# A change to a kernel

A Trainium2 kernel in raw Bass. Each change is traced through the code before it is run; then its result is given, and at the end why.

## The inputs

From the reference program:

~~~python
D_MODEL = 1024
BATCH = 1
SEQ = 128
DEPTH = 1
DEC_BATCH = 1
DEC_SEQ = 512
PAST_LEN = 128
GRID_W = 64
EPS = 1e-6
FOURIER_GROUPS = 8
FOURIER_GROUP_DIM = 128
FOURIER_DIM = FOURIER_GROUPS * FOURIER_GROUP_DIM
D_INNER = 2 * D_MODEL
HEAD_DIM = 64
N_HEADS = D_INNER // HEAD_DIM
N_GROUPS = 4
HEADS_PER_GROUP = N_HEADS // N_GROUPS
D_STATE = 128
GN = N_GROUPS * D_STATE
CONV_DIM = D_INNER + 2 * GN
CONV_W = 5
CHUNK = 128
COL_Z = FOURIER_DIM
COL_XBC = COL_Z + D_INNER
COL_DT = COL_XBC + CONV_DIM
COL_GATE = COL_DT + 2 * N_HEADS
D_IN_PROJ = COL_GATE + 2 * D_MODEL
PEER_HEADS = 8
N_KEYS = 128
N_EXPERTS = N_KEYS * N_KEYS
D_KEY = 256
HALF_KEY = D_KEY // 2
TOPK = 16
TOKEN_BLOCK = 128
kernel_name = 'hybrid_fnet_ssd_peer_diffusion_step'
_drawn_inputs = setup_inputs
def setup_inputs(seed: int = 0) -> dict:
    key = jax.random.key(seed)
    ks = jax.random.split(key, 32)
    f32 = jnp.float32
    nrm = lambda k, shape, s: jax.random.normal(k, shape, f32) * s
    dt0 = jnp.exp(jax.random.uniform(ks[14], (DEPTH, 2, N_HEADS), f32, np.log(1e-3), np.log(1e-1)))
    return {
        'x_prompt': nrm(ks[0], (BATCH, SEQ, D_MODEL), 1.0),
        'x_sample': nrm(ks[1], (DEC_BATCH, DEC_SEQ, D_MODEL), 1.0),
        'state_ssd': nrm(ks[2], (DEC_BATCH, DEPTH, 2, N_HEADS, HEAD_DIM, D_STATE), 0.1),
        'c': nrm(ks[3], (DEC_BATCH, D_MODEL), 1.0),
        'c_ctx': nrm(ks[4], (D_MODEL,), 1.0),
        'w_ada': nrm(ks[5], (DEPTH, D_MODEL, 6 * D_MODEL), 0.3 * D_MODEL ** -0.5),
        'b_ada': nrm(ks[6], (DEPTH, 6 * D_MODEL), 0.02),
        'norm_mix_pre': 1.0 + nrm(ks[7], (DEPTH, D_MODEL), 0.02),
        'norm_mix_post': 1.0 + nrm(ks[8], (DEPTH, D_MODEL), 0.02),
        'norm_ffn_pre': 1.0 + nrm(ks[9], (DEPTH, D_MODEL), 0.02),
        'norm_ffn_post': 1.0 + nrm(ks[10], (DEPTH, D_MODEL), 0.02),
        'w_in': nrm(ks[11], (DEPTH, D_MODEL, D_IN_PROJ), D_MODEL ** -0.5),
        'w_conv': nrm(ks[12], (DEPTH, CONV_W, CONV_DIM), CONV_W ** -0.5),
        'b_conv': nrm(ks[13], (DEPTH, CONV_DIM), 0.02),
        'a_log': jnp.log(jax.random.uniform(ks[15], (DEPTH, 2, N_HEADS), f32, 1.0, 16.0)),
        'dt_bias': dt0 + jnp.log(-jnp.expm1(-dt0)),
        'd_skip': 1.0 + nrm(ks[16], (DEPTH, 2, N_HEADS), 0.1),
        'ssd_norm': 1.0 + nrm(ks[17], (DEPTH, D_INNER), 0.02),
        'w_fourier': nrm(ks[18], (DEPTH, FOURIER_DIM, D_MODEL), FOURIER_DIM ** -0.5),
        'w_ssd_out': nrm(ks[19], (DEPTH, D_INNER, D_MODEL), D_INNER ** -0.5),
        'w_out': nrm(ks[20], (DEPTH, D_MODEL, D_MODEL), D_MODEL ** -0.5),
        'peer_query': nrm(ks[21], (DEPTH, D_MODEL, PEER_HEADS * D_KEY), D_MODEL ** -0.5),
        'peer_sub_keys': nrm(ks[22], (DEPTH, PEER_HEADS, 2, N_KEYS, HALF_KEY), HALF_KEY ** -0.5),
        'peer_u': nrm(ks[23], (DEPTH, N_EXPERTS, D_MODEL), D_MODEL ** -0.5),
        'peer_v': nrm(ks[24], (DEPTH, N_EXPERTS, D_MODEL), D_MODEL ** -0.5),
    }
def setup_inputs(seed=0):
    import zlib
    import numpy as np
    out = dict(_drawn_inputs(seed))
    spreads = {}
    factors = {'state_ssd': 3.555,
     'norm_mix_post': 4.766,
     'norm_ffn_post': 8.0,
     'd_skip': 2.868,
     'ssd_norm': 4.597}
    for name, (base, spread) in spreads.items():
        noise = np.random.default_rng([zlib.crc32(name.encode()), seed]).standard_normal(out[name].shape)
        drawn = base * np.exp(spread * noise) if base else spread * noise
        out[name] = __import__('jax').numpy.asarray(drawn.astype(out[name].dtype))
    for name, factor in factors.items():
        out[name] = (out[name] * factor).astype(out[name].dtype)
    return out
~~~

## The kernel

This version passes the check below. Parts that the changes do not touch are left out, as marked.

~~~python
from contextlib import ExitStack, contextmanager
import numpy as np
import concourse.bass as bass
from concourse import mybir
from concourse.bass import ds
F32 = mybir.dt.float32
BF16 = mybir.dt.bfloat16
U32 = mybir.dt.uint32
I32 = mybir.dt.int32
ACT = mybir.ActivationFunctionType
ALU = mybir.AluOpType
AX = mybir.AxisListType
P = 128
D = 1024
# ... lines 15 to 18 left out
HEADS, HD, NG = 32, 64, 4
# ... lines 20 to 22 left out
TAPS = 5
# ... lines 24 to 28 left out
PH, TOPK, NKEY = 8, 16, 128
# ... lines 30 to 79 left out
def unit_user(n):
    half, pair = (n % 4, n // 4) if n < 8 else divmod(n, 2)
# ... lines 82 to 85 left out
LEAD = 20
CSTEPS = PH * TOPK + LEAD
WITH = {"FO1": (2, 2, 2, 2), "GA0": (2, 2, 2, 2), "GA1": (2, 2, 2, 2), "Z0": (2, 2, 2, 2), "Z1": (2, 2, 2, 2),
        "Z2": (2, 2, 2, 2), "Z3": (2, 2, 2, 2), "GB0": (3, 3, 3, 3), "SO0": (2, 2, 2, 2), "SO1": (2, 2, 2, 2),
        "GB1": (3, 3, 3, 3), "SO2": (2, 2, 2, 2), "SO3": (2, 2, 2, 2), "WO0": (1, 1, 1, 1), "WO1": (1, 1, 1, 1)}
TOPS_AT = {2: (2, 3), 14: (4, 5), 26: (6, 7)}
def gates_before():
    at, done, s = {}, 0, 0
    places = [(name, i) for name in WITH if name[:2] != "WO" for i in range(4)]
    for name, i in places + [(name, i) for i in range(4) for name in ("WO0", "WO1")]:
        at[name, i] = []
        while done >= TOPK * (s + 1):
            at[name, i].append(s)
# ... lines 99 to 101 left out
GATES, GATES_DONE, STEPS_DONE = gates_before()
PICKS = PH * TOPK
APART, WHOLE = (1, 2), (3, 4)
GATHERED = 3 * PICKS
APART_LEAD = 40
V_ROWS, U_ROWS, LATE_ROWS = (0, 1, 2, 3), (4, 5, 6, 7), (6, 7, 8, 9)
def row_slot(kind, k):
    j = k - PICKS
    if kind == "u":
# ... lines 111 to 113 left out
    late = k - (GATHERED - APART_LEAD)
    return V_ROWS[k % 4] if late < 0 else (V_ROWS + LATE_ROWS)[late % 8]
ROW_ORDER = ([row for j in range(PICKS + LEAD) for row in [("u", j)] * (j < PICKS) + [("v", j - LEAD)] * (j >= LEAD)]
             + [row for j in range(2 * PICKS + APART_LEAD)
                for row in [("u", PICKS + j)] * (j < 2 * PICKS) + [("v", PICKS + j - APART_LEAD)] * (j >= APART_LEAD)])
def turns(slots):
    seen, number, before = {}, [], []
    for k, slot in enumerate(slots):
        before.append(seen.get(slot, (0, None))[1])
        seen[slot] = (seen.get(slot, (0, None))[0] + 1, k)
        number.append(seen[slot][0])
    return number, before
ROW_TURN, ROW_BEFORE = turns([row_slot(kind, k) for kind, k in ROW_ORDER])
ROW_NUMBER = {row: n for n, row in enumerate(ROW_ORDER)}
ASTEPS = 2 * PICKS + APART_LEAD
CTX_BESIDE = (5, 5, 5, 5, 0, 0, 0, 0)
APART_BESIDE = (0, 0, 0, 0, 8, 8, 8, 8)
APART_TOP_BESIDE = {2: (0, 1), 6: (2, 3)}
# ... lines 132 to 137 left out
FEATURES = 6
# ... lines 139 to 142 left out
HALF = NKEY // 2
# ... lines 144 to 146 left out
BLOCKS = ([("u", i) for i in FIRST_ORDER]
# ... lines 148 to 150 left out
B_TURN, B_BEFORE = turns(B_SLOT)
B_NUMBER = {blk: n for n, blk in enumerate(BLOCKS)}
U_ORDER = FIRST_ORDER + [HALF + i for i in SECOND_ORDER]
S_NUMBER = {i: n for n, i in enumerate(U_ORDER)}
def after_step(n):
    return 16 * n + 24
START_1 = sum(APART_BESIDE) + APART_EARLY
# ... lines 158 to 163 stand in the diff
    for n in range(2 * PH):
        step = after_step(n)
        if step + 8 < START_1:
            where = ("first", GATES_FIRST[n])
        elif step < START_BETWEEN:
            where = ("build", max(0, step - START_1) * UNITS // sum(APART_BUILD))
# ... lines 170 to 173 left out
        at.setdefault(where, []).append(PH + n)
# ... lines 175 to 179 left out
def mults_at():
    at = {}
    for n in range(HALF):
        at.setdefault(START_BETWEEN + (MULT_LAG + n) * APART_BETWEEN // HALF, []).append(n)
# ... lines 184 to 187 left out
NORM_STEP = max(PICKS + APART_LEAD, START_LAST)
NORM_TOPS = PH + min(pair[0] for j, pair in APART_TOP_AT.items() if j > NORM_STEP)
# ... lines 190 to 192 left out
COPY_AT = {u + 1: i for u, i in BESIDE.items()}
# ... lines 194 to 213 left out
class Chain:
    def __init__(self, eng, sem):
        self.eng, self.sem, self.n, self.marks = eng, sem, 0, 0
    def __call__(self, ins, wait=None):
        ins.then_inc(self.sem, 1)
        self.n, self.marks = self.n + 1, self.marks + 1
        if wait:
            wait(self.eng, self.sem, self.n)
        else:
            self.eng.wait_ge(self.sem, self.n)
    @contextmanager
    def loop(self, count, steps):
        start, before = self.n, self.marks
        with self.eng.Fori(0, count) as i:
            self.n = i * steps + start
            yield i
            assert self.marks - before == steps, (self.marks - before, steps)
        self.n, self.marks = start + count * steps, before + count * steps
def layer_kernel(nc, a, outs):
    y_out, st_out = outs
    with ExitStack() as ctx:
        def sb(name, shape, dt=F32):
            return ctx.enter_context(nc.sbuf_tensor(name, shape, dt))
        def sem(name):
            return ctx.enter_context(nc.semaphore(name))
        bank = [ctx.enter_context(nc.psum_tensor(f"bank{i}", [P, 512], F32)) for i in range(8)]
# ... lines 240 to 247 stand in the diff
        mod = sb("mod", [P, 48, 2])
# ... lines 249 to 262 stand in the diff
        def at(kb, n):
            o = int(kb * KB)
            assert o + n <= 200 * KB, (kb, n)
            return arena[:, o:o + n]
        tab = at(189, 7 * NT * 64).rearrange("p (i t h) -> p i t h", i=7, t=NT)
        dt_, dA, ncs, ecs, ecd, dtd, tmp = (tab[:, i] for i in range(7))
        wdt = at(197.75, KT * 64).rearrange("p (k h) -> p k h", k=KT)
        hT = at(0, KT * TOK).rearrange("p (k t) -> p k t", k=KT)
        ring = [at(20 + 16 * s, 16 * KB) for s in range(2)]
# ... lines 272 to 345 left out
        def row(kind, t):
            return rows[kind][1 if t else 0]
# ... lines 348 to 351 left out
        tables_c = [at(125.75 + 0.5 * i, PICKS) for i in range(3)]
        tables_a = [at(kb, 2 * PICKS) for kb in (198, 199, 108)]
        ij_w = [at(kb, 2 * PICKS).rearrange("p (t n) -> p t n", t=2) for kb in (139.25, 140.25)]
        ij_all = at(139.25, 4 * PICKS).rearrange("p (g n) -> p g n", g=4)
        d_w = at(109, 2 * PICKS).rearrange("p (t n) -> p t n", t=2)
        turned_w = at(131.25, 2 * P)
        features = at(132.25, FEATURES * P).bitcast(BF16).rearrange("p (t f k) -> p t f k", t=2, f=FEATURES)
        squares = at(135.25, 4 * PICKS)
# ... lines 360 to 368 left out
        def entries(which, n, count=1):
            first = PICKS
            got = tables_c[which][:, n:n + count] if n < first else tables_a[which][:, n - first:n - first + count]
            return got.bitcast(I32) if which == 0 else got
        IDX, DTAB, WTAB = range(3)
        scratch = at(118, 6 * KB)
        sw2 = at(118, 256).rearrange("p (h n) -> p h n", h=2)
        cands, cand2 = at(119, 512), at(121, 256)
        small = at(124, 12 * 32).rearrange("p (i n) -> p i n", i=12)
        four = at(122, 4 * 64).rearrange("p (i n) -> p i n", i=4)
        v16s, i16s, tijs, picks = four[:, 0], four[:, 1].bitcast(U32), four[:, 2].bitcast(U32), four[:, 3]
# ... lines 380 to 385 stand in the diff
        pstat = small[:, 10].rearrange("p (w i) -> p w i", w=8)
        esum_a, sums_w = small[:, 11, TOPK:], small[:, 8, TOPK:]
        iota = shp[:, 6, :]
        S = {}
        def s(name):
            if name not in S:
                S[name] = sem(name)
            return S[name]
        NAMES = ("consts_in cond_in cond_rows_in cond_rows_ready x_in pos_in w_free ada_free ada_dots ada_dots_2 cond_rows_2_in cond_rows_2_ready dtT_full dtT_out tr_act tm_full tm_free tr_full tr_free cond_ready ada_rows ada_done coef_ready "
                 "identb_ready x_ready ssq1 var1 std1 xn_ready wdt_in dt_full nega v_ready softp dA_ready cs_full "
                 "tmc_ready exps_ready tabs_ready ch_full ch_free conv_done silu_done cb_full cb_done h0_in "
                 "xd_ready st_full st_free cst_out eb_ready dAg_ready e_full e_done m_done yo_full y_full csb_ready csT_full csT_ready "
# ... lines 398 to 404 stand in the diff
        w_in = [sem("w_slot0_in"), sem("w_slot1_in")]
        ada_in = [sem(f"ada_slot{i}_in") for i in range(4)]
        dot_in = [sem(f"dot_slot{i}_in") for i in range(DOT_SLOTS)]
        dot_2_in = [sem(f"late_dot_slot{i}_in") for i in range(DOT_SLOTS)]
        row_in = [sem(f"row_slot{i}_in") for i in range(10)]
        staged_out = [sem(f"staged_slot{i}_out") for i in range(2)]
        gates_sem = [sem(f"gates_slot{i}_in") for i in range(2)]
        b_in = [sem(f"block_slot{i}_in") for i in range(NSLOT)]
        features_far = nc.dram_tensor("features_far", (P, 2, FEATURES, P), BF16).ap()
# ... lines 414 to 416 left out
        CONSTS = ["shp", "sel", "ada_b", "norms", "ssd_norm", "conv_w", "conv_b", "a_log", "dt_bias", "d_skip"]
# ... lines 418 to 420 left out
                eng.sem_inc(s("waited"), 1)
        @block.sync
        def _(sp):
# ... lines 424 to 432 left out
            for dst, name in ((shp, "shp"), (sel, "sel"), (adab, "ada_b"), (norms, "norms"), (ssdn, "ssd_norm"),
                              (convw, "conv_w"), (convb, "conv_b")):
                sp.dma_start(dst[:], a[name]).then_inc(s("consts_in"), 16)
            for i, name in enumerate(("a_log", "dt_bias", "d_skip")):
                sp.dma_start(hrow[:, i, :], a[name].partition_broadcast(P)).then_inc(s("consts_in"), 16)
# ... lines 438 to 533 left out
            def block_free(n):
                before = B_BEFORE[n]
# ... lines 536 to 539 left out
                kind, i = BLOCKS[before]
# ... lines 541 to 544 left out
            def load_block(n):
                kind, i = BLOCKS[n]
# ... lines 547 to 553 left out
            sp.wait_ge(s("features_done"), 1)
            sp.dma_start(features_far, features).then_inc(s("features_far"), 16)
            half_rhs = IN_TABLE * P // 2
            sp.wait_ge(s("s_full"), max(n + 1 for n in range(HALF) if B_SLOT[n] == 5))
            sp.dma_start(at(40, half_rhs)[0:CODE_ROWS], a["code"][:, 0:half_rhs]).then_inc(s("code_in"), 16)
            sp.wait_ge(s("topk_done"), PH + 6)
            sp.dma_start(at(143.25, half_rhs)[0:CODE_ROWS], a["code"][:, half_rhs:2 * half_rhs]).then_inc(s("code_in"), 16)
            sp.dma_start(at(139.25, half_rhs)[CODE_ROWS - 2:CODE_ROWS], a["code"][CODE_ROWS - 2:, 2 * half_rhs:]).then_inc(s("code_in"), 16)
            sp.wait_ge(s("features_far"), 16)
            by_token = features_far.rearrange("(m g) t f k -> f g t m k", g=IN_TABLE)
            for f in range(FEATURES):
                sp.dma_start(code_lhs[IN_TABLE * f:IN_TABLE * f + IN_TABLE].rearrange("g (t m) k -> g t m k", t=2),
                             by_token[f]).then_inc(s("code_in"), 16)
# ... lines 567 to 576 left out
            sp.wait_ge(s("out_done"), 16 * NT)
            sp.wait_ge(s("cst_out"), NG * 32 + 16)
        @block.tensor
        def _(pe):
# ... lines 581 to 928 left out
            def scores(h):
                for pair in range(2):
                    pe.wait_ge(s("fq_out"), query_unit(2 * h + 1, pair) + 1)
                    if h >= 2:
                        pe.wait_ge(s("fs_out"), 2 * (h - 2) + pair + 1)
# ... lines 934 to 957 left out
            def s_block(i):
                n, number = S_NUMBER[i], B_NUMBER["u", i]
                pe.wait_ge(b_in[B_SLOT[number]], 16 * B_TURN[number])
# ... lines 961 to 966 left out
            def turn_tables():
                pe.wait_ge(s("gw_done"), 1)
                for t in range(2):
                    last = nc.tensor.transpose(bank[7][:, t * P:(t + 1) * P], d_w[:, t, :], ident)
                last.then_inc(s("tw_full"), 1)
            def compare_unit(u):
                if u >= 2:
                    pe.wait_ge(s("hots_done"), u - 1)
# ... lines 975 to 978 left out
                last.then_inc(s("d_full"), 1)
            def build_unit(u):
                pe.wait_ge(s("hots_done"), u + 1)
# ... lines 982 to 987 left out
            def v_block(i):
                number = B_NUMBER["v", i]
                pe.wait_ge(b_in[B_SLOT[number]], 16 * B_TURN[number])
# ... lines 991 to 998 left out
            pe.wait_ge(s("fs_out"), 2 * PH)
# ... lines 1000 to 1002 left out
            pe.wait_ge(s("code_in"), 16 * (3 + FEATURES))
# ... lines 1004 to 1006 left out
            pe.wait_ge(s("tw_out"), 1)
# ... lines 1008 to 1019 left out
        def _(act):
# ... lines 1021 to 1053 left out
            A(hrow[:, 0, :], hrow[:, 0, :], ACT.Exp).then_inc(s("nega"), 1)
# ... lines 1055 to 1136 left out
            def square(n, src, col, dst=None):
                if n >= 3:
                    act.wait_ge(s("sq_done"), n - 2)
                A(dump[n % 2] if dst is None else dst, src, ACT.Square, accum_out=stat[:, col:col + 1]).then_inc(s("sq_done"), 1)
# ... lines 1141 to 1152 left out
            def take_gb(who, name, before):
                for i, t in enumerate(TILES[who]):
                    between(who, name, i)
                    if before:
                        act.wait_ge(s("gt_used"), G[who, before] + i + 1)
# ... lines 1158 to 1167 left out
            def gates(item):
                act.wait_ge(s("u_used"), (item + 1) * TOPK)
# ... lines 1170 to 1174 left out
                if item:
                    act.wait_ge(s("w_done"), item)
                A(ex, entries(DTAB, item * TOPK, TOPK), ACT.Exp, accum_out=esum)
                A(ge, dots[item % 2], ACT.Gelu_apprx_tanh).then_inc(s("ge_done"), 1)
# ... lines 1179 to 1196 left out
            def take_rows(u, kinds, who):
                for kind in kinds:
                    for h in range(2):
                        act.wait_ge(s("row_full"), u + 1)
                        A(rows[kind][who][:, 512 * h:512 * h + 512], bank[6 + h][:, :], ACT.Copy).then_inc(s("row_free"), 1)
# ... lines 1202 to 1278 left out
            act.wait_ge(s("topk_done"), PH)
# ... lines 1280 to 1326 left out
            def tile_norm(n, src, out):
                ch(A(out, src, ACT.Square, accum_out=pstat[:, n, 0:1]))
                A(pstat[:, n, 1:2], pstat[:, n, 0:1], ACT.Sqrt, bias=eps[:], scale=1.0 / D).then_inc(s("pv_done"), 1)
            yv = y_out.rearrange("(t p) c -> p t c", p=P)
            def store(t, turn):
                act.wait_ge(s("out_ready"), turn)
                nc.scalar.dma_start(yv[:, t, :], x1(t)).then_inc(s("out_done"), 16)
# ... lines 1334 to 1349 left out
            def take_s(n, i):
# ... lines 1351 to 1353 left out
                elif i == 32:
                    act.wait_ge(s("topw_done"), 2 * PH)
                elif i == 48:
                    act.wait_ge(s("u_used"), PICKS + 30)
                A(Aw[:, i % HALF, :], bank[4 + n % 2][:, 0:2 * P], ACT.Gelu_apprx_tanh).then_inc(s("s_out"), 1)
            for n, i in enumerate(FIRST_ORDER):
                take_s(n, i)
                if n == 8:
                    act.wait_ge(s("vc_used"), PICKS)
# ... lines 1363 to 1365 left out
                if n == 31:
                    act.wait_ge(s("topw_done"), 2 * PH)
# ... lines 1368 to 1370 left out
                    A(d_w, d_w, ACT.Exp).then_inc(s("ew_done"), 1)
                    act.wait_ge(s("squares_done"), 1)
                    A(by_index[:, :, :, 1, :], squares.rearrange("p (w t k) -> p w t k", w=2, t=2), ACT.Copy).then_inc(s("high_done"), 1)
                for item in APART_GATES.get(("first", n), []):
                    gates(item)
            act.wait_ge(s("tw_full"), 1)
            act.wait_ge(s("features_far"), 16)
            A(turned_w, bank[7][:, 0:2 * P], ACT.Copy).then_inc(s("tw_out"), 1)
            act.wait_ge(s("tw_out"), 1)
# ... lines 1380 to 1387 left out
            def hots(u):
                act.wait_ge(s("d_full"), u + 1)
# ... lines 1390 to 1395 left out
                A(hot_j[u % HOTS], of_j[:, :], ACT.Relu).then_inc(s("hots_done"), 1)
            for u in range(HOTS):
                hots(u)
            for u in range(UNITS):
# ... lines 1400 to 1402 left out
                for item in APART_GATES.get(("build", u), []):
                    gates(item)
            for n, i in enumerate(SECOND_ORDER):
                take_s(HALF + n, HALF + i)
                for item in APART_GATES.get(("between", n), []):
                    gates(item)
            for n, item in enumerate(APART_GATES.get(("last",), [])):
                gates(item)
                if n == 0:
                    act.wait_ge(s("vc_used"), 2 * PICKS)
                    act.wait_ge(s("topk_done"), NORM_TOPS)
# ... lines 1414 to 1416 left out
            act.wait_ge(s("av_done"), NKEY)
            act.wait_ge(s("topk_done"), 3 * PH)
            for t in range(2):
# ... lines 1420 to 1424 left out
                A(pstat[:, 3 + t, 1:2], pstat[:, 3 + t, 0:1], ACT.Identity, bias=pstat[:, 3 + t, 2:3]).then_inc(s("pv_done"), 1)
            for t in range(2):
                act.wait_ge(s("pv_done"), 3 + t)
                A(pstat[:, 3 + t, 3:4], pstat[:, 3 + t, 1:2], ACT.Sqrt, bias=eps[:], scale=1.0 / D).then_inc(s("pv_done"), 1)
            store(3, 3)
            store(4, 4)
            act.wait_ge(s("vc_used"), 3 * PICKS)
# ... lines 1432 to 1435 left out
        def _(pool):
            TT = nc.gpsimd.tensor_tensor
# ... lines 1438 to 1442 left out
            with pool.Fori(0, NG) as g:
# ... lines 1444 to 1446 left out
                for k, (d, c) in enumerate(STATES):
                    if k < 4:
                        wait_alone(pool, s("tr_free"), g * XB_UNITS + T_XB + TURN.index(c) + 1)
                    TT(xd[:, k, :].rearrange("p (r w) -> p r w", r=HG), x8[c],
                       dtd[:, c, ds(g * HG + 32 * d, HG)].unsqueeze(2).broadcast_to([P, HG, HD]),
                       ALU.mult).then_inc(s("xd_ready"), 1)
                def decay_dt(u):
                    c, hq = divmod(u, 2)
                    wait_alone(pool, s("e_done"), g * 20 + 2 * u + 2)
                    eb = Ee[:, 2 * (u % 2) + 1]
                    TT(eb, eb, dt_[:, c, ds(g * HG + 32 + 4 * hq, 4)].unsqueeze(2).broadcast_to([P, 4, P]),
                       ALU.mult).then_inc(s("eb_ready"), 1)
                def x_skip(c):
                    wait_alone(pool, s("y_free"), g * NT + c + 1)
                    TT(xD.rearrange("p (r w) -> p r w", r=HG), x8[c],
                       dsum[:, ds(g * HG, HG)].unsqueeze(2).broadcast_to([P, HG, HD]),
# ... lines 1463 to 1470 left out
            for n, m in enumerate(LATE_DOTS):
                if n >= DOT_SLOTS:
                    pool.wait_ge(s("ada_dots_2"), n - DOT_SLOTS + 1)
                nc.gpsimd.dma_start(dot_rows_2[n % DOT_SLOTS], a["w_ada_t"][P * (m - FIRST_DOT):P * (m - FIRST_DOT + 1), :]).then_inc(dot_2_in[n % DOT_SLOTS], 16)
            def row_free(kind, k):
                before = ROW_BEFORE[ROW_NUMBER[kind, k]]
# ... lines 1477 to 1489 stand in the diff
                    rowbuf[slot], None, a["peer_v"],
                    bass.IndirectOffsetOnAxis(ap=entries(IDX, k), axis=0)).then_inc(row_in[slot], 16)
            pool.wait_ge(s("sc_free"), 4)
# ... lines 1493 to 1498 stand in the diff
                    pool.wait_ge(s("tm_full"), q_end("l", "FO1"))
                if j >= LEAD:
                    v_row(j - LEAD)
            asteps = iter(range(ASTEPS))
            def rows_of_apart(n):
                for _ in range(n):
                    j = next(asteps, None)
                    if j is None:
# ... lines 1507 to 1512 stand in the diff
                        u_row(PICKS + j)
                    if j >= APART_LEAD:
                        v_row(PICKS + j - APART_LEAD)
            rows_of_apart(START_1)
            far = gates_far.rearrange("g p (i t) -> p g i t", i=HALF)
# ... lines 1518 to 1539 left out
        def _(dve):
            for nm in ("y_free",):
                dve.nop().then_inc(s(nm), 1)
            V = nc.vector
            TT, TS, STT, CP = V.tensor_tensor, V.tensor_scalar, V.scalar_tensor_tensor, V.tensor_copy
            ch = Chain(dve, s("dve"))
            def rstd(cols, n, std_sem, var_sem, turn=1):
                TS(cols, cols, 1.0 / n, EPS, ALU.mult, ALU.add).then_inc(s(var_sem), 1)
                dve.wait_ge(s(std_sem), turn)
# ... lines 1549 to 1557 stand in the diff
            CP(maskb[:], shp[:, 4:6, :]).then_inc(s("identb_ready"), 1)
            TT(dsum[:], hrow[:, 2, 0:HEADS], hrow[:, 2, HEADS:], ALU.add)
            dve.wait_ge(s("x_in"), 16)
            dve.wait_ge(s("pos_in"), 16)
            for t in range(1, NT):
                TT(x0[:, t, :], x0[:, t, :], pos0[:, t - 1, :], ALU.add).then_inc(s("x_ready"), 1)
            dve.wait_ge(s("ssq1"), NT)
            rstd(stat[:, 0:NT], D, "std1", "var1")
            ch(V.reciprocal(stat[:, 0:NT], stat[:, 0:NT]))
            dve.wait_ge(s("x_ready"), NT - 1)
            for t in range(NT):
                TS(x0[:, t, :], x0[:, t, :], stat[:, t:t + 1], None, ALU.mult).then_inc(s("xn_ready"), 1)
            def modulation(b, first, end):
                ch(TT(mod[:, first:end], bank[b][:, 0:2 * (end - first)].rearrange("p (m c) -> p m c", c=2),
                      adab[:, first:end].unsqueeze(2).broadcast_to([P, end - first, 2]), ALU.add))
            def one_plus(i, m, n):
                return STT(scl[:, i], mod[:, m * 8:m * 8 + 8, :], 1.0, norms[:, n, :].unsqueeze(2).broadcast_to([P, KT, 2]),
                           ALU.add, ALU.mult)
            blocks_left = iter(range(DOTS_TO - DOTS_FROM))
            def ada_dots(count):
                for i in [next(blocks_left) for _ in range(count)]:
# ... lines 1579 to 1581 left out
                    for c in range(2):
                        last = V.tensor_tensor_reduce(out=(dot_out[i % 2], dot_rows[i % DOT_SLOTS])[c], in0=dot_rows[i % DOT_SLOTS], in1=cond_rows[:, c, :], scale=1.0,
                                                      scalar=0.0, op0=ALU.mult, op1=ALU.add,
# ... lines 1585 to 1590 left out
            for t in range(NT):
                who, u = 1 if t else 0, T_NORM1 + 2 * t
                dve.wait_ge(s("tr_full"), u + 1)
                for k in range(4):
                    last = TS(hT[:, k, t * P:(t + 1) * P], bank[5][:, k * P:(k + 1) * P],
                              scl[:, 0, k, who:who + 1], mod[:, SH1 * 8 + k, who:who + 1], ALU.mult, ALU.add)
# ... lines 1597 to 1604 left out
            all5 = lambda r: r.unsqueeze(1).broadcast_to([P, NT, 64])
            ch(TT(v, b7, all5(hrow[:, 1, :]), ALU.add))
            STT(tmp, v, -1.0, v, ALU.mult, ALU.min).then_inc(s("v_ready"), 1)
            TS(dt_, v, 0.0, None, ALU.max)
            ch(TS(hrow[:, 0, :], hrow[:, 0, :], -1.0, None, ALU.mult))
            dve.wait_ge(s("softp"), 1)
            ch(TT(dt_, dt_, tmp, ALU.add))
            TT(dA, dt_, all5(hrow[:, 0, :]), ALU.mult).then_inc(s("dA_ready"), 1)
            dve.wait_ge(s("cs_full"), 1)
            ch(TS(ncs, b7, -1.0, None, ALU.mult))
            TT(tmp, b0, ncs, ALU.add).then_inc(s("tmc_ready"), 1)
            parts = csb.rearrange("p t d k h -> p (t d) k h")
            left = dtd.rearrange("p t (d h) -> p (t d) h", d=2)
            ch(CP(parts[:, :, 0, :], ncs.rearrange("p t (d h) -> p (t d) h", d=2)))
            ch(TT(left, ncs.rearrange("p t (d h) -> p (t d) h", d=2), parts[:, :, 0, :], ALU.subtract))
            ch(CP(parts[:, :, 1, :], left))
            ch(TT(left, left, parts[:, :, 1, :], ALU.subtract))
            ch(CP(parts[:, :, 2, :], left))
            V.memset(selg[:], 0.0).then_inc(s("csb_ready"), 1)
            dve.wait_ge(s("exps_ready"), 3)
            TT(dtd, dt_, tmp, ALU.mult).then_inc(s("tabs_ready"), 1)
            for lo, hi in ((0, 2), (130, 134), (646, 648)):
                last = V.memset(cin[:, :, lo:hi], 0.0)
# ... lines 1628 to 1642 left out
            def scan_group(g, overlap):
                CP(selg[:], selb[:, ds(g * HG, HG)]).then_inc(s("dAg_ready"), 1)
                for n, t in enumerate(TURN):
                    dve.wait_ge(s("tr_full"), g * XB_UNITS + T_XB + n + 1)
                    CP(xtok[:, t, :], bank[5 + n % 2][:, :]).then_inc(s("tr_free"), 1)
                convolve(g, 5)
                dve.wait_ge(s("tr_full"), g * XB_UNITS + T_XB + 6)
                CP(Btok[:, 0:4, :], bank[6][:, :].rearrange("p (t c) -> p t c", t=4)).then_inc(s("tr_free"), 1)
                dve.wait_ge(s("tr_full"), g * XB_UNITS + T_XB + 7)
                CP(Btok[:, 4, :], bank[5][:, 0:P]).then_inc(s("tr_free"), 1)
# ... lines 1653 to 1658 left out
                for k, (d, c) in enumerate(STATES):
                    if c:
# ... lines 1661 to 1665 left out
                        TT(there, there, bank[k % 2][:, :], ALU.add).then_inc(s("st_free"), 1)
                    else:
                        dve.wait_ge(s("st_full"), g * 8 + k + 1)
                        CP(cst[:, d, :], bank[k % 2][:, :]).then_inc(s("st_free"), 1)
                    if k == 2 and overlap:
                        convolve(g + 1, 1)
                def chunk_out(c):
# ... lines 1673 to 1683 left out
                    TT(yc, yc, bank[5 + c % 2][:, :], ALU.add).then_inc(s("y_free"), 1)
# ... lines 1685 to 1707 left out
            def add_bias(first, end):
                ch(TT(mod[:, first:end], mod[:, first:end], adab[:, first:end].unsqueeze(2).broadcast_to([P, end - first, 2]),
                      ALU.add))
            def times_norm(i, m, n):
                return TT(scl[:, i], mod[:, m * 8:m * 8 + 8, :], norms[:, n, :].unsqueeze(2).broadcast_to([P, KT, 2]), ALU.mult)
# ... lines 1713 to 1715 left out
            CP(csT[0:96, 0:4].rearrange("p t d l -> p (t d l)"), bank[5][0:96, :].bitcast(BF16))
            CP(csT[0:96, 4].rearrange("p d l -> p (d l)"), bank[6][0:96, :].bitcast(BF16)[:, 0:2 * P]).then_inc(s("csT_ready"), 1)
# ... lines 1718 to 1720 left out
            def times_z(who, j):
                for i, t in enumerate(TILES[who]):
# ... lines 1723 to 1727 left out
            def times_ga(who, j):
                for i, t in enumerate(TILES[who]):
# ... lines 1730 to 1734 left out
            def merge(who, name):
                j = int(name[-1])
                for i, t in enumerate(TILES[who]):
# ... lines 1738 to 1742 left out
                    TT(ao, ao, g_, ALU.add).then_inc(s("gt_used"), 1)
                    beside(who, name, i)
            def rstd(cols, n, turn):
                TS(cols, cols, 1.0 / n, EPS, ALU.mult, ALU.add).then_inc(s("var"), 1)
                dve.wait_ge(s("std"), turn)
                ch(V.reciprocal(cols, cols))
            def rstd_y(first, end, turn):
                dve.wait_ge(s("sq_done"), max(SQ_Y[t, 3] for t in range(first, end)))
                cols = stat[:, 30 + first:30 + end]
                ch(V.tensor_reduce(cols, stat[:, 10 + 4 * first:10 + 4 * end].rearrange("p (t j) -> p t j", j=4), AX.X, ALU.add))
                TS(cols, cols, 1.0 / DI, EPS, ALU.mult, ALU.add).then_inc(s("var"), 1)
                dve.wait_ge(s("std"), turn)
                V.reciprocal(cols, cols).then_inc(s("rstdy"), 1)
            def add_mix(t):
# ... lines 1757 to 1759 left out
                ch(TT(cols, stat[:, 36 + 2 * t:37 + 2 * t], stat[:, 37 + 2 * t:38 + 2 * t], ALU.add))
                rstd(cols, D, ROOT_M[t])
                ch(STT(mix(t), mix(t), cols, row(0, t), ALU.mult, ALU.mult))
                TT(x1(t), x1(t), mix(t), ALU.add).then_inc(s("x1_done"), 1)
            def make_h2(t, tmp_, dst):
                dve.wait_ge(s("sq_done"), SQ_X[t])
                rstd(stat[:, 51 + t:52 + t], D, ROOT_N[t])
                ch(STT(tmp_, x1(t), stat[:, 51 + t:52 + t], row(1, t), ALU.mult, ALU.mult))
                TT(dst, tmp_, row(2, t), ALU.add).then_inc(s("h2_ready"), 1)
            def best16(vals, idx, src, src2):
                ch(V.max(vals[:, 0:8], src))
                V.max_index(idx[:, 0:8], vals[:, 0:8], src)
                ch(V.match_replace(src2, vals[:, 0:8], src, LOWEST))
                ch(V.max(vals[:, 8:16], src2))
                ch(V.max_index(idx[:, 8:16], vals[:, 8:16], src2))
            def scores_of(item):
                t, h = divmod(item, PH)
                if t in APART:
                    dve.wait_ge(s("fs_out"), 2 * h + 2)
                if t in WHOLE:
                    dve.wait_ge(s("fs_out"), 2 * h + 1)
# ... lines 1781 to 1786 stand in the diff
                v16, i16, tij, pick = views
                flat = lambda x: x[:, 0:2 * n * TOPK].rearrange("p (g k) -> p g k", g=2 * n)
                tv, tp = (x[:, 0:n * TOPK].rearrange("p (q k) -> p q k", q=n) for x in (tvs, tps))
                cand = cands[:, 0:256 * n].rearrange("p (q a b) -> p q a b", q=n, a=TOPK)
                for q, item in enumerate(items):
# ... lines 1792 to 1820 stand in the diff
                to = dots[item % 2][:, m:m + 1] if item < PH else entries(WTAB, k)
                dve.wait_ge(row_in[slot], 16 * ROW_TURN[ROW_NUMBER["u", k]])
                V.tensor_tensor_reduce(out=rowbuf[slot], in0=rowbuf[slot], in1=h2c if item < PH else h2a[:, item // PH - 1, :],
                                       scale=1.0, scalar=0.0, op0=ALU.mult, op1=ALU.add, accum_out=to).then_inc(s("u_used"), 1)
            def weights(item):
                dve.wait_ge(s("ge_done"), item + 1)
                if item < PH:
                    ch(V.reciprocal(erec, esum))
                    STT(entries(WTAB, item * TOPK, TOPK), ge, erec, ex, ALU.mult, ALU.mult).then_inc(s("w_done"), 1)
                else:
                    w = entries(WTAB, item * TOPK, TOPK)
                    ch(V.reciprocal(erec, esum_a[:, item - PH:item - PH + 1]))
                    ch(STT(w, w, erec, entries(DTAB, item * TOPK, TOPK), ALU.mult, ALU.mult))
            def v_add(k):
                slot, w = row_slot("v", k), entries(WTAB, k)
                pv = pv_c if k < PICKS else pv_a[k // PICKS - 1]
                dve.wait_ge(row_in[slot], 16 * ROW_TURN[ROW_NUMBER["v", k]])
                if k % PICKS == 0:
                    TS(pv, rowbuf[slot], w, None, ALU.mult).then_inc(s("vc_used"), 1)
                else:
                    dve.wait_ge(s("vc_used"), k)
                    STT(pv, rowbuf[slot], w, pv, ALU.mult, ALU.add).then_inc(s("vc_used"), 1)
            def context_step(j):
                if j < PH * TOPK:
                    u_dot(j)
                if LEAD - 1 <= j < CSTEPS - 1 and j % TOPK == LEAD - 1 - TOPK:
                    weights(j // TOPK - 1)
                    dve.wait_ge(s("w_done"), j // TOPK)
                if j >= LEAD:
                    v_add(j - LEAD)
                if j in TOPS_AT:
                    top(*TOPS_AT[j])
            steps = iter(range(CSTEPS))
            def context_steps(n):
                for _ in range(n):
                    j = next(steps, None)
                    if j is not None:
# ... lines 1858 to 1861 left out
            dots_left = iter(enumerate(LATE_DOTS))
            def late_dots(count):
                for n, m in [next(dots_left) for _ in range(count)]:
                    dve.wait_ge(dot_2_in[n % DOT_SLOTS], 16 * (n // DOT_SLOTS + 1))
                    dve.wait_ge(s("ada_dots_2"), n)
                    for c in range(2):
                        to = (dot_out_2, dot_rows_2[n % DOT_SLOTS])[c]
                        last = V.tensor_tensor_reduce(out=to, in0=dot_rows_2[n % DOT_SLOTS], in1=cond_rows_2[c], scale=1.0,
                                                      scalar=0.0, op0=ALU.mult, op1=ALU.add, accum_out=mod[:, m, c:c + 1])
# ... lines 1871 to 1889 left out
            def put_fourier(f):
# ... lines 1891 to 1894 left out
                TT(ft[:, EVEN:LAT][:, ::-1], even, odd, ALU.add)
                CP(ft[:, 0:EVEN:EVEN - 1], b[:, 0:EVEN:EVEN - 1])
                CP(FT[:, f, 0:P], bank[2 + f % 2][:, 0:P]).then_inc(s("d2_free"), 1)
            for f in range(KT):
# ... lines 1899 to 1901 left out
                CP(Pq[:, f % 2, LAT:], bank[(7, 4)[f % 2]][:, 0:2 * P]).then_inc(s("d1_dve"), 1)
# ... lines 1903 to 1908 left out
            for j in range(2):
                times_ga("c", j)
            for j in range(4):
                merge("c", f"SO{j}")
            dve.wait_ge(s("x1c_in"), 16)
            dve.wait_ge(s("row_free"), 8)
# ... lines 1915 to 1920 stand in the diff
                beside("l", "FO1", i)
            for j in range(2):
                times_ga("l", j)
            for j in range(4):
                times_z("l", j)
            rstd_y(1, NT, ROOT_Y["l"])
# ... lines 1927 to 1936 left out
            for t in LAT4:
                last = TT(x1(t), x1(t), pos1[:, t - 1, :], ALU.add)
            ch(last)
            dve.wait_ge(s("row_free"), 16)
            for n, t in enumerate(WO_ORDER):
# ... lines 1942 to 1945 left out
            asteps = iter(range(ASTEPS))
            def apart_steps(n):
                for _ in range(n):
                    j = next(asteps, None)
                    if j is None:
                        return
                    if j < 2 * PICKS:
                        u_dot(PICKS + j)
                    if j >= APART_LEAD:
                        if j % TOPK == APART_LEAD % TOPK:
                            weights(PH + (j - APART_LEAD) // TOPK)
                        v_add(PICKS + j - APART_LEAD)
                    if j in APART_TOP_AT:
                        if APART_TOP_AT[j][0] == NORM_TOPS - PH:
                            dve.wait_ge(s("pv_done"), 2)
                        top(*(PH + n for n in APART_TOP_AT[j]))
# ... lines 1962 to 1965 left out
            def result(t, pv, gain, done, n):
                dve.wait_ge(s("pv_done"), done)
                ch(V.reciprocal(pstat[:, n, 2:3], pstat[:, n, 1:2]))
                ch(STT(pv, pv, pstat[:, n, 2:3], gain, ALU.mult, ALU.mult))
                TT(x1(t), pv, x1(t), ALU.add).then_inc(s("out_ready"), 1)
            def results_whole():
                for t in WHOLE:
                    dve.wait_ge(s("pv_done"), 2 + t)
                    ch(V.reciprocal(pstat[:, t, 2:3], pstat[:, t, 3:4]))
                    for half in range(2):
                        part = slice(512 * half, 512 * half + 512)
                        ch(STT(pv_a[0][:, part], bank[2 * (t - 3) + half][:, :], pstat[:, t, 2:3], row(3, 1)[:, part],
                               ALU.mult, ALU.mult))
                    TT(x1(t), pv_a[0], x1(t), ALU.add).then_inc(s("out_ready"), 1)
            def weigh_whole():
                dve.wait_ge(s("ew_done"), 1)
                by_head = d_w.rearrange("p t (h k) -> p (t h) k", h=PH)
                ch(V.tensor_reduce(sums_w, by_head, AX.X, ALU.add))
                ch(V.reciprocal(sums_w, sums_w))
                TT(by_head, by_head, sums_w.unsqueeze(2).broadcast_to([P, 2 * PH, TOPK]), ALU.mult).then_inc(s("gw_done"), 1)
# ... lines 1986 to 2005 left out
            dve.wait_ge(s("topw_done"), 2 * PH)
            all_ij = ij_all.rearrange("p g k -> p (g k)")
            TT(squares, all_ij, all_ij, ALU.mult).then_inc(s("squares_done"), 1)
            apart_steps(SOFTMAX_AT)
            weigh_whole()
            dve.wait_ge(s("high_done"), 1)
            by_index = features.rearrange("p t (w c) k -> p w t c k", w=2)
            TT(by_index[:, :, :, 2, :], squares.rearrange("p (w t k) -> p w t k", w=2, t=2), by_index[:, :, :, 1, :],
               ALU.subtract).then_inc(s("features_done"), 1)
# ... lines 2015 to 2018 left out
def shape_constants():
    f = np.float32
    i = np.arange(P)
    shp = np.zeros((P, 7, P), f)
# ... lines 2023 to 2046 left out
    of = np.zeros((2, CODE_ROWS, IN_TABLE, P), f)
# ... lines 2048 to 2081 left out
def kernel(**inputs):
# ... lines 2083 to 2088 left out
    outs = (nc.dram_tensor("y_out", (TOK, D), F32, kind="ExternalOutput").ap(),
            nc.dram_tensor("state_out", (2, P, DI), F32, kind="ExternalOutput").ap())
# ... lines 2091 to 2095 left out
~~~

## The check

Each version is built for the chip and then run in the instruction-level simulator with its race detector on. The run must end, and the outputs must be finite and agree with the reference within bounds. A version can fail by a data race, a semaphore race, a deadlock, NaN or inf, wrong values, a read of memory that it has not written, or a refusal by the build. The simulator fills memory that was never written with NaN and refuses most reads of bytes that still belong to an earlier tile. The race detector takes semaphore waits and drains, with what follows from them, as order. Queue order serves between TensorE's matmuls and transposes, except in the row-tile case below; on another engine it does not order a compute instruction's write after an earlier compute instruction's read, whatever the distance. It also counts as data races, when nothing orders them, two engines on one PSUM bank and 32-partition quadrant, reads included; two matmuls from different row tiles of one tiling mode into one bank and quadrant; and two Pool instructions in which different Q7 cores both read or both write the same 16 partitions, the cores being counted from each operand's start partition. A wait on an engine's compute instruction covers its earlier compute instructions. Most reads of SBUF or PSUM bytes last written under another tensor's name are refused, padding included.

## Change 1, to the kernel above

~~~diff
--- before.py
+++ after.py
@@ -158,6 +158,29 @@
 START_BETWEEN = START_1 + sum(APART_BUILD)
 START_LAST = START_BETWEEN + APART_BETWEEN
 APART_TOP_AT = {42 if n == 4 else START_BETWEEN if n == 6 else 16 * n - 14: (n, n + 1) for n in range(4, 2 * PH, 2)}
+def searches():
+    at = [((0,), 0, 0), ((1,), 0, 0)] + [(pair, j + 1, 0) for j, pair in TOPS_AT.items()]
+    c, a = STEPS_DONE + 8, 0
+    for h in range(PH):
+        at.append(((3 * PH + h, 4 * PH + h), c, a))
+        c = min(CSTEPS, c + CTX_BESIDE[h])
+        if h in APART_TOP_BESIDE:
+            at.append((tuple(PH + n for n in APART_TOP_BESIDE[h]), c, a))
+        a += APART_BESIDE[h]
+    return at + [(tuple(PH + n for n in pair), CSTEPS, j + 1) for j, pair in sorted(APART_TOP_AT.items())]
+SEARCHES = searches()
+SEARCH_OF = {item: n for n, found in enumerate(SEARCHES) for item in found[0]}
+def searches_before(kind, k):
+    context, apart = 0, 0
+    before = ROW_BEFORE[ROW_NUMBER[kind, k]]
+    if before is not None:
+        kind_before, k_before = ROW_ORDER[before]
+        if k_before < PICKS:
+            context = k_before + 1 + (kind_before == "v") * LEAD
+        else:
+            apart = k_before - PICKS + 1 + (kind_before == "v") * APART_LEAD
+    passed = sum(c < context or a < apart for _, c, a in SEARCHES)
+    return max(passed, SEARCH_OF[k // TOPK] + 1)
 GATES_FIRST = (28, 36, 51)
 def gates_of_apart():
     at = {}
@@ -240,8 +263,9 @@
         shp = sb("shape_consts", [P, 7, P])
         sel = sb("sel_sb", [P, HEADS])
         ident, tri, ones = shp[:, 0, :], [shp[:, 1, :], shp[:, 2, :]], shp[:, 3, :]
-        identb = sb("identb", [P, P], BF16)
-        maskb = sb("maskb", [P, 2, P], BF16)
+        scan_consts = sb("scan_consts", [P, 512])
+        identb = scan_consts[:, 0:P // 2].bitcast(BF16)
+        maskb = scan_consts[:, P // 2:3 * P // 2].bitcast(BF16).rearrange("p (d l) -> p d l", d=2)
         eps = sb("eps", [P, 1])
         cond = sb("cond_sb", [P, KT, 2])
         adab = sb("adab_sb", [P, 48])
@@ -249,14 +273,14 @@
         norms = sb("norms_sb", [P, 4, KT])
         scl = sb("scl", [P, 4, KT, 2])
         ssdn = sb("ssdn_sb", [P, 16])
-        convw = sb("convw_sb", [P, 24, TAPS])
+        convw = scan_consts[:, 192:192 + 24 * TAPS].rearrange("p (i k) -> p i k", k=TAPS)
         convb = sb("convb_sb", [P, 24])
-        hrow = sb("hrow", [P, 3, 2 * HEADS])
+        hrow = scan_consts[:, 288:288 + 6 * HEADS].rearrange("p (i h) -> p i h", i=3)
         dsum = sb("dsum", [P, HEADS])
         selb = sb("selb", [P, HEADS], BF16)
         selg = sb("selg", [P, HG], BF16)
         stat = sb("stat", [P, 64])
-        places = sb("places", [P, 4, TOPK], U32)
+        places = scan_consts.bitcast(BF16).rearrange("p (g m k) -> p g m k", g=4, k=TOPK)
         masks = sb("masks", [P, 2, TOPK], U32)
         KB = 256
         arena = sb("arena", [P, 200 * KB])
@@ -380,6 +404,8 @@
         small64 = at(124, 64)
         tvs, tps = small64[:, 0:32], small64[:, 32:64].bitcast(U32)
         i16fs = small[:, 2].bitcast(BF16)
+        tij16s = small[:, 3].bitcast(BF16)
+        radix = small[:, 4, 0:2]
         dots = [small[:, 7, 0:TOPK], small[:, 11, 0:TOPK]]
         ge, ex = small[:, 7, TOPK:], small[:, 8, 0:TOPK]
         esum, erec = small[:, 9, 0:1], small[:, 9, 1:2]
@@ -398,7 +424,7 @@
                  "y_free xD_ready d1_full d1_act d1_dve d2_act d2_full d2_free chm_in posm_in gt_used "
                  "sq_done var std rstdy row_full row_free x1c_in x1_in pos1_in x1_done h2_ready "
                  "keys_in keys_l_in fq_full fq_out fs_full fs_out sc_full sc_free topk_done topw_done ge_done w_done u_used "
-                 "vc_used pv_done out_ready out_done ew_done gw_done tw_full tw_out squares_done high_done features_done features_far code_in d_full hots_done "
+                 "vc_used pv_done out_ready out_done ew_done gw_done tw_full tw_out squares_done high_done features_done features_far code_in d_full hots_done marked "
                  "g_full g_done gs_staged gm_done s_full s_out av_done dve act waited")
         for nm in NAMES.split():
             s(nm)
@@ -1477,13 +1503,38 @@
                 if before is not None:
                     kind_before, k_before = ROW_ORDER[before]
                     pool.wait_ge(s("u_used" if kind_before == "u" else "vc_used"), k_before + 1)
+            pch = Chain(pool, s("pick"))
+            picked = iter(enumerate(SEARCHES))
+            picks_done = [0]
+            def picks_for(kind, k):
+                while picks_done[0] < searches_before(kind, k):
+                    m, (items, _, _) = next(picked)
+                    n, (t, h) = len(items), divmod(items[0], PH)
+                    e4 = cands[:, 0:256 * n].bitcast(BF16).rearrange("p (g m k) -> p g m k", g=2 * n, k=TOPK)
+                    number = i16fs[:, 0:2 * n * TOPK].rearrange("p (g m) -> p g m", g=2 * n)
+                    pool.wait_ge(s("marked"), m + 1)
+                    pch(TT(e4, e4, number.unsqueeze(3).broadcast_to([P, 2 * n, TOPK, TOPK]), ALU.mult))
+                    for m_left in (8, 4, 2):
+                        pch(TT(e4[:, :, 0:m_left], e4[:, :, 0:m_left], e4[:, :, m_left:2 * m_left], ALU.add))
+                    if t in WHOLE:
+                        TT(ij_all[:, :, TOPK * h:TOPK * h + TOPK], e4[:, :, 0, :], e4[:, :, 1, :],
+                           ALU.add).then_inc(s("topw_done"), n)
+                    else:
+                        pch(TT(picks[:, 0:2 * n * TOPK].rearrange("p (g k) -> p g k", g=2 * n), e4[:, :, 0, :], e4[:, :, 1, :],
+                               ALU.add))
+                        pch(TT(picks[:, 0:n * TOPK], picks[:, 0:n * TOPK], picks[:, n * TOPK:2 * n * TOPK], ALU.add))
+                        nc.gpsimd.tensor_copy(entries(IDX, items[0] * TOPK, n * TOPK),
+                                              picks[:, 0:n * TOPK]).then_inc(s("topk_done"), n)
+                    picks_done[0] = m + 1
             def u_row(k):
+                picks_for("u", k)
                 row_free("u", k)
                 slot = row_slot("u", k)
                 nc.gpsimd.indirect_dma_start(
                     rowbuf[slot], None, a["peer_u"],
                     bass.IndirectOffsetOnAxis(ap=entries(IDX, k), axis=0)).then_inc(row_in[slot], 16)
             def v_row(k):
+                picks_for("v", k)
                 row_free("v", k)
                 slot = row_slot("v", k)
                 nc.gpsimd.indirect_dma_start(
@@ -1493,6 +1544,7 @@
             for j in range(CSTEPS):
                 if j < PICKS:
                     if j % TOPK == 0:
+                        picks_for("u", j)
                         pool.wait_ge(s("topk_done"), j // TOPK + 1)
                     u_row(j)
                 if j == LEAD - 1:
@@ -1507,6 +1559,7 @@
                         return
                     if j < 2 * PICKS:
                         if j % TOPK == 0:
+                            picks_for("u", PICKS + j)
                             pool.wait_ge(s("topk_done"), PH + j // TOPK + 1)
                         if j == 32:
                             pool.wait_ge(s("out_done"), 16)
@@ -1549,9 +1602,6 @@
             dve.wait_ge(s("consts_in"), 16 * len(CONSTS))
             CP(identb[:], ident)
             CP(selb[:], sel[:])
-            row16 = shp[:, 6, 0:TOPK].unsqueeze(1).broadcast_to([P, 2, TOPK])
-            CP(places[:, 2:4, :], row16)
-            TS(places[:, 0:2, :], row16, float(TOPK), None, ALU.mult)
             V.memset(masks[:, 0, :], TOPK * (TOPK - 1))
             V.memset(masks[:, 1, :], TOPK - 1)
             V.memset(eps[:], EPS)
@@ -1781,6 +1831,7 @@
                 src = (score_c[:, h * 256:h * 256 + 256] if t == 0 else score_a[item - PH] if t in APART
                        else score_w[:, t - 3, h * 256:h * 256 + 256])
                 return src.rearrange("p (h n) -> p h n", h=2)
+            searched = {"topk_done": 0, "topw_done": 0, "last": None}
             def top(*items):
                 n = len(items)
                 views = [x[:, 0:2 * n * TOPK].rearrange("p (h q k) -> p h q k", h=2, q=n) for x in (v16s, i16s, tijs, picks)]
@@ -1792,29 +1843,30 @@
                     src = scores_of(item)
                     for half in range(2):
                         best16(v16[:, half, q, :], i16[:, half, q, :], src[:, half, :], sw2[:, half, :])
-                CP(i16fs[:, 0:2 * n * TOPK], i16s[:, 0:2 * n * TOPK])
+                t, h = divmod(items[0], PH)
+                if searched["last"]:
+                    dve.wait_ge(s(searched["last"]), searched[searched["last"]])
+                searched["last"] = "topw_done" if t in WHOLE else "topk_done"
+                searched[searched["last"]] += n
+                if t in WHOLE:
+                    CP(i16fs[:, 0:2 * n * TOPK], i16s[:, 0:2 * n * TOPK])
+                else:
+                    TT(i16fs[:, 0:2 * n * TOPK].rearrange("p (h k) -> p h k", h=2),
+                       i16s[:, 0:2 * n * TOPK].rearrange("p (h k) -> p h k", h=2),
+                       radix.unsqueeze(2).broadcast_to([P, 2, n * TOPK]), ALU.mult)
                 ch(TT(cand, v16[:, 0].unsqueeze(3).broadcast_to([P, n, TOPK, TOPK]),
                       v16[:, 1].unsqueeze(2).broadcast_to([P, n, TOPK, TOPK]), ALU.add))
                 for q in range(n):
                     best16(tv[:, q, :], tp[:, q, :], cands[:, 256 * q:256 * q + 256], cand2)
-                t, h = divmod(items[0], PH)
                 over = (d_w[:, :, TOPK * h:TOPK * h + TOPK] if t in WHOLE else
                         entries(DTAB, items[0] * TOPK, n * TOPK).rearrange("p (q k) -> p q k", q=n))
                 TT(over, tv, tv[:, :, 0:1].broadcast_to([P, n, TOPK]), ALU.subtract)
                 ch(TT(tij, tp.unsqueeze(1).broadcast_to([P, 2, n, TOPK]), masks[:].unsqueeze(2).broadcast_to([P, 2, n, TOPK]),
                       ALU.bitwise_and))
-                e4 = cands[:, 0:256 * n].bitcast(BF16).rearrange("p (g k m) -> p g k m", g=2 * n, m=TOPK)
-                place = places[:, 0:4:3 - n, :]
-                ch(TT(e4, place.unsqueeze(2).broadcast_to([P, 2 * n, TOPK, TOPK]),
-                      flat(tijs).unsqueeze(3).broadcast_to([P, 2 * n, TOPK, TOPK]), ALU.is_equal))
-                ch(TT(e4, e4, flat(i16fs).unsqueeze(2).broadcast_to([P, 2 * n, TOPK, TOPK]), ALU.mult))
-                if t in WHOLE:
-                    V.tensor_reduce(ij_all[:, :, TOPK * h:TOPK * h + TOPK], e4, AX.X, ALU.add).then_inc(s("topw_done"), n)
-                else:
-                    ch(V.tensor_reduce(flat(picks), e4, AX.X, ALU.add))
-                    half = picks[:, 0:n * TOPK], picks[:, n * TOPK:2 * n * TOPK]
-                    STT(entries(IDX, items[0] * TOPK, n * TOPK), half[0], float(NKEY), half[1],
-                        ALU.mult, ALU.add).then_inc(s("topk_done"), n)
+                ch(CP(tij16s[:, 0:2 * n * TOPK], tijs[:, 0:2 * n * TOPK]))
+                e4 = cands[:, 0:256 * n].bitcast(BF16).rearrange("p (g m k) -> p g m k", g=2 * n, k=TOPK)
+                TT(e4, places[:, 0:4:3 - n], flat(tij16s).unsqueeze(2).broadcast_to([P, 2 * n, TOPK, TOPK]),
+                   ALU.is_equal).then_inc(s("marked"), 1)
             def u_dot(k):
                 item, m = divmod(k, TOPK)
                 slot = row_slot("u", k)
@@ -1915,6 +1967,11 @@
             add_mix(0)
             make_h2(0, mix_c, h2c)
             dve.wait_ge(s("sc_free"), 4)
+            row16 = shp[:, 6, 0:TOPK].unsqueeze(1).unsqueeze(3).broadcast_to([P, 2, TOPK, TOPK])
+            CP(places[:, 2:4], row16)
+            ch(TS(places[:, 0:2], row16, float(TOPK), None, ALU.mult))
+            V.memset(radix[:, 0:1], float(NKEY))
+            ch(V.memset(radix[:, 1:2], 1.0))
             top(0)
             top(1)
             for i in range(4):
~~~

### Trace

1. The hunks in order.
 - `searches`, `SEARCHES`, `SEARCH_OF`, `searches_before`: a build-time list of the order of `top` calls, and how many each row gather must follow.
 - Allocation: `scan_consts` [P, 512] F32 replaces `identb`, `maskb`, `convw`, `hrow` and `places`, all of which become views of it.
 - `small` gains `tij16s` (row 3) and `radix` (row 4, two words).
 - Names: semaphore `marked`, and `pick` through `s("pick")`.
 - Pool: `picks_for` does the multiply, fold and index build, called from `u_row`, `v_row` and before the two `topk_done` waits.
 - DVE: the early fill of `places` goes. `top` ends at the equality mask with `marked`, and waits on the previous search. `places` and `radix` are filled before `top(0)`.

2. Space. The old tensors took 256 + 512 + 480 + 768 + 256 = 2272 bytes per partition, and the new one takes 2048. Space shrinks. The `places` view needs 4 x 16 x 16 bf16 = 1024 elements = 2048 bytes, which is exactly `scan_consts`.

3. Word ranges of the views, with P = 128, TAPS = 5, HEADS = 32.
 - `identb`: 0:64.
 - `maskb`: `P // 2:3 * P // 2` = 64:192, 256 bf16 per partition, shape [P, 2, 128].
 - `convw`: `192:192 + 24 * TAPS` = 192:312.
 - `hrow`: `288:288 + 6 * HEADS` = 288:480.
 Question: do `convw` and `hrow` meet? 192 + 120 = 312 and `hrow` starts at 288, so words 288 to 311 belong to both. In `convw` they are flat entries 96 to 119, that is unit 19 from tap 1 and units 20 to 23 whole. In `hrow` they are `hrow[:, 0, 0:24]`, the first 24 of the 64 `a_log` values.

4. Are both ranges live at once? The sync block writes them back to back. First come the seven loads of `for dst, name in ((shp, "shp"), ... (convw, "conv_w"), (convb, "conv_b"))`, each `sp.dma_start(dst[:], a[name]).then_inc(s("consts_in"), 16)`. Then come `sp.dma_start(hrow[:, i, :], a[name].partition_broadcast(P)).then_inc(s("consts_in"), 16)` for `a_log`, `dt_bias` and `d_skip`. The printed lines have no wait between the `conv_w` load and the `a_log` load. Both name all 128 partitions and bytes 1152 to 1247 of `scan_consts`. The Trainium skill's DMA page says that two DMAs through the same engine are not ordered in their writes and that only the completion semaphore orders them. The sole count is `dve.wait_ge(s("consts_in"), 16 * len(CONSTS))`, 160, on DVE, which is after both. So the two writes are unordered: a write-write data race on the first lines that load constants.

5. Would values survive if the race were ignored? `a_log` landing last puts A-log values into the taps of units 19 to 23. Then `A(hrow[:, 0, :], hrow[:, 0, :], ACT.Exp)` and the DVE multiply by -1.0 rewrite the same words before the convolutions read them. The values would be wrong too, but that is met after the loads.

6. Remaining places: lifetime of `places`. It covers all the scan constants, and its fill stands after `add_mix(0)`, `make_h2(0, mix_c, h2c)` and `sc_free` 4. The scan, whose convolution uses `convw`, and the early DVE tables come earlier in DVE order. Late readers of `identb` or `maskb` on TensorE in left-out lines cannot be checked. `CP(places[:, 2:4], row16)` has source shape [P, 2, 16, 16] with the value varying along m, as the new `p (g m k)` order wants. `ch` on the following `TS` covers the `CP`, and `radix` is closed by its own `ch`.

7. Arithmetic of the search. The index, at most 127, times `radix` 128 gives at most 16256, seven significant bits, exact in bf16. The mask is 0 or 1 with one match along m. The folds 8, 4, 2 add pairs with at most one nonzero, then `e4[:, :, 0, :]` + `e4[:, :, 1, :]` finishes. 16256 + 127 = 16383 in fp32 `picks` is exact, and `tensor_copy` turns it to int32. For the whole tiles `CP` keeps plain indices, so `ij_all` keeps its meaning. For n = 1, `places[:, 0:4:3]` picks groups 0 and 3, scaled by 16 and unscaled, which matches g = 2. For n = 2, all four groups pair with (half, q). `tij16s` holds at most 240, exact in bf16.

8. Ordering of DVE and Pool over `cands`, `i16fs` and `picks`. Pool waits `marked` m + 1 before its first multiply. The mask instruction carries the increment and follows the chained writes; a wait on it covers the earlier `i16fs` write. In the next `top`, DVE waits `searched["last"]` before rewriting `i16fs` and `cand`; its preceding `best16` writes only `v16s`, `i16s` and `sw2` (at 118, one KiB, below `cands` at 119), none of which Pool reads. Search 0 has no earlier one, and its `last` is None. Totals: after `top(0)` it waits `topk_done` 1, then 2, then pairs; the Pool increments are 1, 1, 2 and so on, matching n. `pch` separates each Pool read-after-write. Operands are SBUF only, so Pool can access them.

9. Order of searches. First trip: `searches_before("u", 0)` has no predecessor and gives `SEARCH_OF[0] + 1` = 1, so Pool handles search 0 after mark 1. Item 2 comes at context step 2, so its entry is c = 3; a slot released by context step 3 needs context 4, and 3 < 4 counts that search as passed. Middle: item 8 is in the apart pair (8, 9) at head 2. The gather of row u128 asks `SEARCH_OF[8] + 1`, covering the whole-tile searches before it. Last: `APART_TOP_AT` entries use c = `CSTEPS` and a = j + 1, and the gather for a later apart row passes them once its predecessor step is past j. The printed part shows no cycle; DVE `beside` placement is partly left out.

10. Weighing. The overlap of words 288:312 between `convw` and `hrow` is certain by arithmetic, and the two loads are issued with no wait between them. It is met at the constants load, before any search and before any output could be compared. The wrong taps come second. The forecast is a data race reported on the constant loads.

Verdict before the run: it fails with a data race (chance of passing: 3 in 100).

### Result

The version failed with a data race.

~~~text
RaceCondition: Single-core race (core 0)
WRITE(scan_consts) without proper synchronization with prior op WRITE(scan_consts) that updates consts_in to 96, but this WRITE only waited on consts_in >= 0. Both are SDMA packets (numbered per (queue, engine) ring, over the whole run, in the order their producers registered them): prior is packets on HWDGE queue of SP (qSPDynamicHW) engines 0,1,2,3,4,5,6,7,8,9,10,11,12,13,14,15 (#8 on engine 0); current is packets on HWDGE queue of SP (qSPDynamicHW) engines 0,1,2,3,4,5,6,7,8,9,10,11,12,13,14,15 (#10 on engine 0): same ring (engine 0), but no packet from #8 up to (not including) #10 carries D [cut]
Prior Instruction I-61 :  SP DMACopy out=[dt.float32@scan_consts_set+192:[[512, 128], [1, 120]]] in=[dt.float32@in_conv_w_set:[[120, 128], [1, 120]]] queue=qSPDynamicHW mode=Copy oob_is_err=True cce_op=AluOpType.bypass single_packet=False ant_dge_precooked=True  update:S[consts_in]+=16
Current Instruction I-63 :  SP DMACopy out=[dt.float32@scan_consts_set+288:[[512, 128], [1, 64]]] in=[dt.float32@in_a_log_set:[[0, 128], [1, 64]]] queue=qSPDynamicHW mode=Copy oob_is_err=True cce_op=AluOpType.bypass single_packet=False ant_dge_precooked=True  update:S[consts_in]+=16
~~~

## Trying a fix

Steps 3 and 4 found this fault: I-61 writes 120 words of `scan_consts` from 192 (`conv_w`), and I-63 writes 64 from 288 (`a_log`). The `hrow` slice is at fault. It must start where `convw` ends, at 312; a wait would still lose taps.

~~~diff
--- before.py
+++ after.py
@@ -276,5 +276,5 @@
         convw = scan_consts[:, 192:192 + 24 * TAPS].rearrange("p (i k) -> p i k", k=TAPS)
         convb = sb("convb_sb", [P, 24])
-        hrow = scan_consts[:, 288:288 + 6 * HEADS].rearrange("p (i h) -> p i h", i=3)
+        hrow = scan_consts[:, 312:312 + 6 * HEADS].rearrange("p (i h) -> p i h", i=3)
         dsum = sb("dsum", [P, HEADS])
         selb = sb("selb", [P, HEADS], BF16)
~~~

`hrow` now takes words 312 to 503, inside the 512 of `scan_consts`, so the four constant views are disjoint and no space is added. The constant loads can then land in any order. The remaining risk is the later fill of `places` over all four views: a late reader of `identb` or `maskb` in left-out lines would race with it. The search handshake looks sound in the printed lines, so a pass is likely. Chance of passing: 88 in 100.

The patched version passed the check.

The patched version passed the check, so the shared words were the only fault that stopped it; it was not run on a chip. The patch cures the fault: `hrow` takes words 312 to 503, apart from the other constants. No order is added, no part of the change is given up, and the printed lines show no other place to mend. The run also met no race from the later fill of `places`.

## Why change 1 failed

The rule that decides the case is on the Trainium skill's DMA page: two DMAs through one queue are not ordered in their writes, and the completion semaphore is what orders them. Before the change `convw_sb` and `hrow` were separate tensors, which kept the same loads apart without a wait. A chip would be harmed too: in either landing order one table is corrupt, and an added wait would not save it.

The trace in hindsight. The forecast before the change was right. Step 3 decided it, and step 4 followed the two loads to the race. Recounted: 2272 bytes before against 2048 after, the shared bytes 1152 to 1247, and the first shared tap, unit 19 tap 1, all hold.

Step 4 calls the wait on DVE the sole count, which is shown for the printed lines only. Step 5 follows the order in which `a_log` lands last; its wrong values were not run. Step 7 misreads the slice for n = 1: `places[:, 0:4:3 - n]` has a step of 2 and picks groups 0 and 2, not 0 and 3. Group 2 is unscaled as well, so the match with g = 2 stands. Step 6 left late readers of `identb` and `maskb` open, and step 9 left DVE `beside` placement open, both on left-out lines. The patched version keeps the fill of `places` and the search schedule, and the check found neither a race nor a deadlock there.

To carry over. When separate tensors are packed into one as hand-numbered column views, compute each view's end from its own shape and compare it with the next start. Views that share words while both are live lose data even where the loads are ordered; `places` may cover the others if its fill is ordered after their last use.
